# A change to a kernel

A Trainium2 kernel in raw Bass. Each change is traced through the code before it is run; then its result is given, and at the end why.

## The inputs

From the reference program:

~~~python
D_MODEL = 1024
BATCH = 1
SEQ = 256
DEPTH = 1
GRID_W = 64
CTX_LEN = 256
N_MIXERS = 2
N_HEADS = 16
HEAD_DIM = D_MODEL // N_HEADS
NA_MAX_ROWS = 8
NA_COLS = 16
POOL_SIZES = (2, 4, 8, 16)
N_POOL_GROUPS = len(POOL_SIZES)
POOL_GROUP_DIM = D_MODEL // N_POOL_GROUPS
N_EXPERTS = 32
TOP_K = 4
D_EXPERT = D_MODEL
SWIGLU_LIMIT = 7.0
SWIGLU_ALPHA = 1.702
RMS_EPS = 1e-6
N_ATTN_LAYERS = (DEPTH + N_MIXERS - 1) // N_MIXERS
N_POOL_LAYERS = DEPTH // N_MIXERS
kernel_name = 'hybrid_natten_pool_moe_dit'
_drawn_inputs = setup_inputs
def setup_inputs(seed: int = 0) -> dict:
    key = jax.random.key(seed)
    ks = jax.random.split(key, 20)
    f32 = jnp.float32
    D = D_MODEL
    nrm = lambda k, shape, s: jax.random.normal(k, shape, f32) * s
    return {
        'x': nrm(ks[0], (BATCH, SEQ, D), 1.0),
        'c': nrm(ks[1], (BATCH, D), 1.0),
        'ctx': nrm(ks[2], (BATCH, CTX_LEN, D), 1.0),
        'c_ctx': nrm(ks[3], (D,), 1.0),
        'ada_w': nrm(ks[4], (DEPTH, D, 6 * D), 0.5 * D ** -0.5),
        'ada_b': nrm(ks[5], (DEPTH, 6 * D), 0.02),
        'norm_g': 1.0 + nrm(ks[6], (DEPTH, 4, D), 0.05),
        'na_w_qkv': nrm(ks[7], (N_ATTN_LAYERS, D, 3 * D), D ** -0.5),
        'na_w_o': nrm(ks[8], (N_ATTN_LAYERS, D, D), D ** -0.5),
        'na_rpb': nrm(ks[9], (N_ATTN_LAYERS, N_HEADS, 2 * NA_MAX_ROWS - 1, 2 * NA_COLS - 1), 0.1),
        'pool_w': nrm(ks[10], (N_POOL_LAYERS, N_POOL_GROUPS, POOL_GROUP_DIM, POOL_GROUP_DIM), POOL_GROUP_DIM ** -0.5),
        'pool_b': nrm(ks[11], (N_POOL_LAYERS, N_POOL_GROUPS, POOL_GROUP_DIM), 0.02),
        'pool_scale': 1.0 + nrm(ks[12], (N_POOL_LAYERS, D), 0.1),
        'moe_w_router': nrm(ks[13], (DEPTH, D, N_EXPERTS), D ** -0.5),
        'moe_b_router': nrm(ks[14], (DEPTH, N_EXPERTS), 0.01),
        'moe_w_up': nrm(ks[15], (DEPTH, N_EXPERTS, D, 2 * D_EXPERT), D ** -0.5),
        'moe_b_up': nrm(ks[16], (DEPTH, N_EXPERTS, 2 * D_EXPERT), 0.02),
        'moe_w_down': nrm(ks[17], (DEPTH, N_EXPERTS, D_EXPERT, D), D_EXPERT ** -0.5),
        'moe_b_down': nrm(ks[18], (DEPTH, N_EXPERTS, D), 0.02),
    }
def setup_inputs(seed=0):
    import zlib
    import numpy as np
    out = dict(_drawn_inputs(seed))
    spreads = {}
    factors = {'na_rpb': 4.332, 'moe_b_up': 8.0, 'moe_b_down': 8.0, 'moe_b_router': 2.778}
    for name, (base, spread) in spreads.items():
        noise = np.random.default_rng([zlib.crc32(name.encode()), seed]).standard_normal(out[name].shape)
        drawn = base * np.exp(spread * noise) if base else spread * noise
        out[name] = __import__('jax').numpy.asarray(drawn.astype(out[name].dtype))
    for name, factor in factors.items():
        out[name] = (out[name] * factor).astype(out[name].dtype)
    return out
~~~

## The kernel

This version passes the check below. Parts that the changes do not touch are left out, as marked.

~~~python
from contextlib import ExitStack
import concourse.bass as bass
import numpy as np
from concourse import mybir
from concourse.alu_op_type import AluOpType as ALU
F32 = mybir.dt.float32
F32R = mybir.dt.float32r
BF16 = mybir.dt.bfloat16
I32 = mybir.dt.int32
ACT = mybir.ActivationFunctionType
AX = mybir.AxisListType
P = 128
D = 1024
TOK = 256
CTX = 256
KC = D // P
HEADS, HD = 16, 64
GRID_W, ROWS, WIN = 64, 4, 16
RPB_ROWS, RPB_COLS = 15, 31
E, TOPK = 32, 4
SLOTS = 64
TWICE = (6, 14, 22)
HALVES = (2, 4, 9, 11, 17, 19, 26, 28)
HALF_SLOTS = SLOTS // 2
SMALL_SHARE = TOK * TOPK * len(HALVES) // (E - 2)
MAX_EXTRA = SMALL_SHARE // (HALF_SLOTS + 1) + (TOK * TOPK - SMALL_SHARE) // (SLOTS + 1) + 1
SECOND = E - 1
FIXED_PLACES = E - 1
PLACE_OF = [p for p in range(FIXED_PLACES) for _ in range(2 if p in TWICE else 1)] + [FIXED_PLACES]
FIXED = len(PLACE_OF) - 1
NCOL = FIXED + 1 + MAX_EXTRA + 1
EPS = 1e-6
NEG = -1.0e30
NOT_A_LOGIT = -3.0e38
# ... lines 35 to 41 stand in the diff
def build(nc, x, c, ctx_in, c_ctx, ada_w, ada_b, norm_g, w_qkv, w_o, rpb, w_router, b_router,
          w_up, b_up, w_down, b_down, out):
    with ExitStack() as st:
# ... lines 45 to 51 left out
        pair = [st.enter_context(nc.psum_tensor(f"pair{i}", [P, 2, HALF], F32)) for i in range(4)]
        bank = [pair[i // 2][:, i % 2, :] for i in range(8)]
# ... lines 54 to 58 left out
        bias = tokens[:, :, :].rearrange("p a d -> p (a d)")[:, 0:BIAS_SLOTS * BIAS_ROWS * GRID_W].rearrange(
# ... lines 60 to 63 left out
        hT = hT_mem[:, :].rearrange("p (k t) -> p k t", k=KC)
# ... lines 65 to 69 left out
        q_mem = sb("q_mem", [P, KC * TOK])
        qT = q_mem[:, :].rearrange("p (k t) -> p k t", k=KC)
# ... lines 72 to 102 left out
        adab = sb("adab", [P, 3, HALF])
# ... lines 104 to 114 left out
        ident = sb("ident", [P, P])
        ones = sb("ones", [P, P])
        before = sb("before", [P, P])
# ... lines 118 to 123 left out
        condT = sb("condT", [P, KC, 32])
        gcol = sb("gcol", [P, 2 * KC])
        ada_rows = sb("ada_rows", [2 * KC, P])
        scol, hcol = sb("scol", [P, 4, 2, 2]), sb("hcol", [P, 4, 2, 2])
# ... lines 128 to 136 left out
        wr = sb("wr", [P, KC, E])
        br = sb("br", [P, E])
# ... lines 139 to 147 left out
        heavy, small_one, my_turn, twice, over, done = (tables[0:E, a:a + 1] for a in range(264, 270))
        middle_turn, heavy_lead, chosen_turn, upto, left, small_lead, at_half = (tables[0:E, a:a + 1] for a in range(272, 279))
# ... lines 150 to 155 left out
        zeros = sb("zeros", [1, P + HALF], BF16)
# ... lines 157 to 164 left out
        slot_in = [sem(f"slot_in{i}") for i in range(RING)]
        expert_in = [sem(f"expert_in{j}") for j in range(PER)]
        ring_free = sem("ring_free")
        split_step, x_split, ctx_high, ctx_split = sem("split_step"), sem("x_split"), sem("ctx_high"), sem("ctx_split")
        w_split, split_used = sem("w_split"), sem("split_used")
        in_g0, gcol_ready, cols_ready = sem("in_g0"), sem("gcol_ready"), sem("cols_ready")
        rowsT_done, mod_dve, mod_act = sem("rowsT_done"), sem("mod_dve"), sem("mod_act")
        in_c, in_adab, in_x, in_ctx = sem("in_c"), sem("in_adab"), sem("in_x"), sem("in_ctx")
        in_router, in_gain, in_res = sem("in_router"), sem("in_gain"), sem("in_res")
        in_bdown, in_bup, out_done = sem("in_bdown"), sem("in_bup"), sem("out_done")
        in_bias = [sem(f"in_bias{i}") for i in range(BIAS_SLOTS)]
        pool_step = sem("pool_step")
# ... lines 177 to 180 left out
        rows_ready, bc_done = sem("rows_ready"), sem("bc_done")
        bc_dve, bc_act = sem("bc_dve"), sem("bc_act")
        ssq_ready, ms_ready, rstd_ready = sem("ssq_ready"), sem("ms_ready"), sem("rstd_ready")
        mod_ready, tr_done, tr_act = sem("mod_ready"), sem("tr_done"), sem("tr_act")
        proj_done, proj_act, proj_dve = sem("proj_done"), sem("proj_act"), sem("proj_dve")
# ... lines 186 to 206 left out
        y_ready, y_split, slot_gates = sem("y_ready"), sem("y_split"), sem("slot_gates")
        lin_done, y_done = sem("lin_done"), sem("y_done")
        heavy_ready, heavy_counted, over_ready = sem("heavy_ready"), sem("heavy_counted"), sem("over_ready")
# ... lines 210 to 216 stand in the diff
            return (n + 8) % RING
        def tiles(b):
            rows = HALF_SLOTS if isinstance(b, int) and b < FIXED and PLACE_OF[b] in HALVES else SLOTS
            return P // rows, rows, D * rows // P
# ... lines 221 to 227 left out
                return late[:, :]
            return ring[:, 2 * i - 4:2 * i - 2, :].rearrange("p s n -> p (s n)")
        def proj_here(eng, i):
# ... lines 231 to 248 stand in the diff
            return ring[:, slot_of(n + i // 2), D * (i % 2):D * (i % 2) + D]
        def load_bias(eng, h):
            s = h % BIAS_SLOTS
            for half in range(2):
                first = (h * RPB_ROWS + 5 - half) * RPB_COLS + 15 - (GRID_W - 1)
                src = bass.AP(rpb.tensor, first, [[1, GRID_W], [RPB_COLS, BIAS_ROWS], [1, GRID_W]])
                dst = bias[64 * half:64 * half + 64, s, :]
                eng.dma_start(dst.rearrange("p (i c) -> p i c", i=BIAS_ROWS), src).then_inc(in_bias[s], 16)
        def number_of_blocks(eng):
# ... lines 258 to 264 stand in the diff
        BC_AT = [1, 3, 5, 7]
        ADA2_AT = 10
        block = st.enter_context(nc.Block())
# ... lines 268 to 288 stand in the diff
                src = source(n)
                dst = wchunk(n)
                if len(src.shape) == 3:
# ... lines 292 to 301 stand in the diff
                load_bias(sp, h)
            for n in range(ADA1, WO):
                load(n)
            for h in range(BIAS_SLOTS, HEADS):
                sp.wait_ge(bias_used, 2 * ((h - BIAS_SLOTS) // 2 + 1))
                load_bias(sp, h)
            for n in range(WO, EXP):
                load(n)
            up_2k = w_up[0].rearrange("e (j p k) n -> e j p (k n)", p=P, k=2)
            down_4k = w_down[0].rearrange("e (j p k) n -> e j p (k n)", p=P, k=4)
            def load_chunk(e, j, p):
                src = (up_2k[bass.ds(e, 1), j] if j < UPS else down_4k[bass.ds(e, 1), j - UPS])
                sp.dma_start(expert_chunk(p, j), src.rearrange("a p n -> (a p) n")).then_inc(expert_in[j], 16)
            def load_expert(e, p, chunks=range(PER)):
                for j in chunks:
                    sp.wait_ge(ring_free, EXP + PER * p + j - BUFS + 1)
                    sp.wait_ge(expert_in[j], 16 * p)
                    load_chunk(e, j, p)
            sp.wait_ge(ring_free, ADA2 + 1)
            sp.dma_start(bup, b_up[0]).then_inc(in_bup, 16)
            for j in range(3, PER):
                sp.wait_ge(ring_free, ADA2 + 2 * (j - 2) + 2)
                load_chunk(0, j, 0)
            sp.wait_ge(s_done, DUOS)
            load_chunk(0, 0, 0)
            sp.wait_ge(bias_used, DUOS)
            load_chunk(0, 1, 0)
            sp.wait_ge(bup_split, 1)
# ... lines 330 to 346 left out
            for t in range(2):
                for i in range(2):
                    h = slice(HALF * i, HALF * i + HALF)
                    sp.wait_ge(fin_ready, 2 * t + (i + 1))
                    sp.dma_start(out[0][P * t:P * t + P, h], tmp[:, t, h]).then_inc(out_done, 16)
            sp.wait_ge(out_done, 64)
        @block.gpsimd
        def _(pool):
            g = nc.gpsimd
            n = 0
            g.memset(ones[:, :], 1.0).then_inc(pool_step, 1)
            g.memset(ident[:, :], 0.0).then_inc(pool_step, 1)
# ... lines 359 to 362 left out
            pool.wait_ge(pool_step, 2)
# ... lines 364 to 371 left out
            g.affine_select(out=ident[:, :], in_=ident[:, :], compare_op=ALU.not_equal, fill=1.0, base=0,
# ... lines 373 to 375 left out
            def powers(k, cols):
                pool.wait_ge(ms_ready, k + 1)
# ... lines 378 to 388 stand in the diff
                       allow_small_or_imprecise_dtypes=True).then_inc(pool_step, 1)
            pool.wait_ge(pool_step, 4)
            g.iota(wmask[:, :], [[1, GRID_W]], base=0, channel_multiplier=0,
                   allow_small_or_imprecise_dtypes=True).then_inc(pool_step, 1)
            pool.wait_ge(pool_step, 5)
            g.tensor_scalar(qcol[:, :], qcol[:, :], -float(WIN // 2), 0.0, ALU.add, ALU.max).then_inc(pool_step, 1)
            pool.wait_ge(pool_step, 6)
            g.tensor_scalar(qcol[:, :], qcol[:, :], float(GRID_W - WIN), 0.0, ALU.min, ALU.add).then_inc(pool_step, 1)
            pool.wait_ge(pool_step, 7)
            g.tensor_scalar(wmask[:, :], wmask[:, :], qcol[:, 0:1], None, ALU.subtract).then_inc(pool_step, 1)
            pool.wait_ge(pool_step, 8)
            g.tensor_scalar(wtmp[:, 0, :], wmask[:, :], 0.0, NEG, ALU.is_lt, ALU.mult).then_inc(pool_step, 1)
            g.tensor_scalar(wtmp[:, 1, :], wmask[:, :], float(WIN - 1), NEG, ALU.is_gt, ALU.mult).then_inc(pool_step, 1)
# ... lines 402 to 407 stand in the diff
                                h_high[j][:, :, TOK:2 * TOK], ALU.subtract).then_inc(ctx_split, 1)
            def gain_row(i):
                if i == 1:
                    pool.wait_ge(split_used, 24)
                else:
                    pool.wait_ge(bc_dve, 2 * i - 2)
                pool.dma_start(gain, norm_g[0][i:i + 1, :].to_broadcast([P, D])).then_inc(in_gain, 16)
            def mask_bias(h):
# ... lines 416 to 418 left out
                g.tensor_tensor(rows8, rows8, wmask[:, :].unsqueeze(1).to_broadcast([P, BIAS_ROWS, GRID_W]),
                                ALU.add).then_inc(bias_ready, 1)
# ... lines 421 to 433 left out
            for k in range(2, 6):
                powers(k, 1)
            powers(6, 1)
            powers(7, 1)
        @block.scalar
        def _(sc):
            s = nc.scalar
            sc.dma_start(crow[0:KC, :], c.rearrange("a (k p) -> (a k) p", p=P)).then_inc(in_c, 16)
            sc.dma_start(crow[KC:2 * KC, :], c_ctx.rearrange("(k p) -> k p", p=P)).then_inc(in_c, 16)
            sc.dma_start(grow[0:KC, :], norm_g[0][0:1, :].rearrange("a (k p) -> (a k) p", p=P)).then_inc(in_g0, 16)
# ... lines 444 to 450 stand in the diff
            sc.wait_ge(cond_ready, 1)
# ... lines 452 to 478 stand in the diff
            def take_shift2(i):
                sc.wait_ge(bc_done, 2 + i + 1)
                s.activation(shift2[:, HALF * i:HALF * i + HALF], bank[7][:, :], ACT.Copy).then_inc(bc_act, 1)
            def softmax_exp(m):
# ... lines 483 to 485 left out
                for j in range(2):
                    s.activation(probs[2 * (m % 2) + j], pair[m % 2][:, j, :], ACT.Exp, bias=nmax[:, m % 2, j:j + 1],
                                 accum_out=psum_p[:, m % 2, j:j + 1]).then_inc(exp_ready, 1)
            def take_probsT(m):
                sc.wait_ge(pT_done, m + 1)
                if m >= 2:
                    sc.wait_ge(o_done, m - 1)
                a = 2 * (m % 2)
# ... lines 494 to 500 stand in the diff
                    sc.dma_start(ada_rows[k:k + 4, :], adab[row:row + 1, g, :].rearrange("a (m p) -> a m p", p=P)).then_inc(in_rows, 16)
            for m in range(DUOS):
# ... lines 503 to 507 left out
                if m - 2 in BC_AT[2:]:
                    take_shift2(BC_AT.index(m - 2) - 2)
# ... lines 510 to 512 left out
            def take_exp_gate(t):
                sc.wait_ge(exp_gate_in, t + 1)
                s.activation(small[:, 8 + t, :], small[:, t, :], ACT.Exp, bias=nmax[:, 0, t:t + 1]).then_inc(exp_gate, 1)
            def take_x1T(t, half):
                i = 2 * t + half
                sc.wait_ge(x1T_done, i + 1)
                s.activation(x1T[:, 4 * half:4 * half + 4, P * t:P * t + P], bank[i][:, :].rearrange("p (k t) -> p k t", k=4),
                             ACT.Copy).then_inc(x1T_ready, 1)
            def take_part_logit(t):
                sc.wait_ge(part_logit_done, t + 1)
                s.activation(part_logit[:, t, :], bank[4 + 2 * t][:, 0:P], ACT.Copy).then_inc(part_logit_ready, 1)
# ... lines 524 to 588 left out
        def _(ve):
# ... lines 590 to 599 left out
            ve.wait_ge(pool_step, 2)
# ... lines 601 to 603 left out
            def make_turns():
# ... lines 605 to 609 left out
                while b <= FIXED:
# ... lines 611 to 614 left out
                    else:
                        while end <= FIXED and turns[PLACE_OF[end]] - end == turns[PLACE_OF[b]] - b:
                            end += 1
                        d.tensor_scalar(turn[:, b:end], block_no[:, b:end], float(turns[PLACE_OF[b]] - b), None, ALU.add)
                    b = end
                d.tensor_scalar(number[:, :], pmod[0:E, :], 1.0, None, ALU.add)
                d.tensor_scalar(last_one[:, :], pmod[0:E, :], float(SECOND), None, ALU.is_equal)
                step(d.tensor_scalar(middle[:, :], pmod[0:E, :], float(SECOND), None, ALU.is_lt))
                for p in TWICE:
                    b = PLACE_OF.index(p) + 1
                    d.memset(turn_rank[:, b:b + 1], -float(SLOTS))
                step(d.scalar_tensor_tensor(middle[:, :], pmod[0:E, :], 0.0, middle[:, :], ALU.is_gt, ALU.mult))
# ... lines 627 to 633 stand in the diff
                for t in range(2 * part, 2 * part + 2):
# ... lines 635 to 663 stand in the diff
                h = hT[:, 2 * j:2 * j + 2, 0:TOK]
                step(d.tensor_copy(h_high[j][:, :, 0:TOK], h))
                d.tensor_tensor(hT_low[:, 2 * j:2 * j + 2, 0:TOK], h, h_high[j][:, :, 0:TOK], ALU.subtract).then_inc(x_split, 1)
            def high_ctx(j):
                ve.wait_ge(mod_dve, 4 + j + 1)
# ... lines 669 to 713 stand in the diff
                ve.wait_ge(bc_done, i + 1)
                h = slice(HALF * i, HALF * i + HALF)
                d.tensor_tensor(gate1[:, h], bank[7][:, :], gain[:, h], ALU.mult).then_inc(bc_dve, 1)
            def scores(m):
# ... lines 718 to 721 left out
                sl, b0 = pair[m % 2][:, :, 0:256], 2 * p % BIAS_SLOTS
                d.tensor_tensor(sl, sl, bias[:, b0:b0 + 2, 2 * GRID_W * (1 - t):2 * GRID_W * (1 - t) + 256], ALU.add).then_inc(bias_used, 1)
# ... lines 724 to 732 left out
            def take_o(p):
                ve.wait_ge(o_done, 2 * p + 2)
                d.tensor_copy(by_row(oT[:, p, :]), backwards(bank[6][:, 0:TOK])).then_inc(o_ready, 1)
# ... lines 736 to 937 left out
            def finish(t):
                ve.wait_ge(gated, t + 1)
                ve.wait_ge(rstd_ready, 7 + t)
                for i in range(2):
                    h = slice(HALF * i, HALF * i + HALF)
                    d.scalar_tensor_tensor(tmp[:, t, h], tmp[:, t, h], rstd[:, 6 + t, 0:1], x1[:, t, h],
                                           ALU.mult, ALU.add).then_inc(fin_ready, 1)
# ... lines 945 to 953 left out
        def _(pe):
            mm, tr = nc.tensor.matmul, nc.tensor.transpose
# ... lines 956 to 958 left out
            tr(bank[1][:, 2 * KC:4 * KC], grow, ident[0:2 * KC, 0:2 * KC])
            tr(bank[1][:, 0:2 * KC], csig, ident[0:2 * KC, 0:2 * KC]).then_inc(c_T, 1)
            pe.wait_ge(cond_ready, 2)
            def idle_products(dst, count):
                for _ in range(count):
                    mm(dst[:, 0:P], ident[:, :], ident[:, :], start=True, stop=True)
            def transpose_tokens(i):
# ... lines 966 to 1020 stand in the diff
                    elif k == KC - 1:
                        last.then_inc(proj_done, 1)
            def score(m):
# ... lines 1024 to 1026 left out
                for j in range(2):
                    p0 = HD * j
                    last = mm(pair[m % 2][:, j, :], qT[p0:p0 + HD, p, P * t:P * t + P], kT[p0:p0 + HD, p, :],
# ... lines 1030 to 1039 left out
            def mix(m):
# ... lines 1041 to 1044 left out
                for kc in range(4):
                    for j in range(2):
                        h = 2 * p + j
# ... lines 1048 to 1055 stand in the diff
            for m in range(DUOS):
                if m == ADA2_AT:
                    pe.wait_ge(bc_act, 2)
                    ada(2, 7)
                if m >= 1:
                    transpose_probs(m - 1)
                if m + 2 < DUOS:
                    score(m + 2)
# ... lines 1064 to 1070 stand in the diff
                    else:
                        pe.wait_ge(bc_act, 1)
                    broadcast(1, BC1[i:i + 1], [7])
                if m >= 2:
                    mix(m - 2)
# ... lines 1076 to 1082 stand in the diff
            pe.wait_ge(o_ready, HEADS // 2)
            for t in range(2):
                for i in range(2):
                    for k in range(KC):
                        if t == 0 and i == 0 and k % 2 == 0:
                            chunk_here(pe, WO + k // 2)
                        if t == 1 and i == 1 and k == 0:
                            pe.wait_ge(wr_ready, 1)
                        last = mm(bank[4 + 2 * t + i][:, :], oT[:, k, P * t:P * t + P],
                                  wpair(WO, k)[:, HALF * i:HALF * i + HALF], start=k == 0, stop=k == KC - 1)
                        if t == 1 and i == 1 and k % 2 == 1:
                            last.then_inc(ring_free, 1)
# ... lines 1095 to 1098 left out
            mm(bank[3][:, 0:E], ones[:, :], wr_sum, start=True, stop=True).then_inc(logit0_done, 1)
# ... lines 1100 to 1131 left out
            def gather(b, frees=False):
                parts, rows, cols = tiles(b)
# ... lines 1134 to 1141 left out
            def transpose_xe(b):
                pe.wait_ge(xe_ready, b + 1)
                for j in range(KC // tiles(b)[0]):
                    c0 = 2 * P * (j // 2) + j % 2
# ... lines 1146 to 1196 left out
            def block_step(b, p, is_first=False, is_again=False, is_last=True):
                parts, rows, cols = tiles(b)
                def up_out(half, n):
                    out_ = bank[half][rows * n:rows * n + rows, 0:cols]
                    return out_ if parts == 2 else out_.rearrange("p (c j) -> p c j", j=2)
                def up_columns(w, half, n):
                    c0 = D * half + HALF * (n if parts == 2 else n // 2)
# ... lines 1204 to 1284 left out
                for k in range(KC):
                    half, j = k // 4, k % 4
# ... lines 1287 to 1291 left out
                    for n in range(parts):
                        c0 = cols * n % HALF
# ... lines 1294 to 1328 left out
~~~

## The check

Each version is built for the chip and then run in the instruction-level simulator with its race detector on. The run must end, and the outputs must be finite and agree with the reference within bounds. A version can fail by a data race, a semaphore race, a deadlock, NaN or inf, wrong values, a read of memory that it has not written, or a refusal by the build. The simulator fills memory that was never written with NaN and refuses most reads of bytes that still belong to an earlier tile.

## Change 1, to the kernel above

~~~diff
--- before.py
+++ after.py
@@ -35,7 +35,11 @@
 LIMIT, ALPHA = 7.0, 1.702
 HALF = 512
 RING = 12
-ADA0, QK, VV, ADA1, ADA2, WO, EXP = 0, 8, 16, 20, 28, 36, 40
+ADA0, KK, VV, ADA1, ADA2, WO, EXP = 0, 12, 16, 20, 28, 36, 40
+QQ = (4, 9, 10, 11)
+ADA0_CHUNKS = ((0, 1, 2, 3), (5, 6, 7, 8))
+ADA0_FREED = (4, 9)
+Q_BANK = 4
 PER, UPS = 6, 4
 BUFS = 9
 BIAS_SLOTS, BIAS_ROWS = 10, 6
@@ -210,7 +214,8 @@
         part_done, acc_done = sem("part_done"), sem("acc_done")
         gated, fin_ready = sem("gated"), sem("fin_ready")
         def chunk_here(eng, n):
-            eng.wait_ge(slot_in[n % RING], 16 * (n // RING + 1))
+            twice = n % RING in ADA0_CHUNKS[0] + ADA0_CHUNKS[1]
+            eng.wait_ge(slot_in[n % RING], 16 * (n // RING + 1 + twice))
         def expert_chunk_here(eng, p, j):
             eng.wait_ge(expert_in[j], p * 16 + 16)
         def slot_of(n):
@@ -231,18 +236,25 @@
             if i % 8 == 7:
                 eng.wait_ge(split_used, i + 1)
             else:
-                eng.wait_ge(proj_done, i + 1 - i // 8)
+                eng.wait_ge(proj_done, KC // 2 + i - 8 + 1 - (i - 8) // 8)
+        def q_bank(b):
+            return bank[Q_BANK + b][:, :]
+        def step_chunk(s):
+            return (QQ[s // 2] if s < KC else KK + (s - KC) // 2)
         def step_columns(s):
-            what, k = s // KC, s % KC
-            if what < 2:
-                return slot_of(QK + k), slice(D * what, D * what + D)
-            return slot_of(VV + k // 2), slice(D * (k % 2), D * (k % 2) + D)
+            return slot_of(step_chunk(s)), slice(D * (s % 2), D * (s % 2) + D)
         def token_rows(src):
             return src[0].rearrange("(t p) d -> p t d", p=P)
         def by_row(t):
             return t.rearrange("p (r c) -> p r c", c=GRID_W)
         def backwards(t):
             return by_row(t)[:, :, ::-1]
+        def two_rows(b):
+            return by_row(q_mem[:, HALF * b:HALF * b + HALF])
+        def ada_row(k):
+            return 2 * (k // 4) + k % 2
+        def ada_group(k):
+            return k // 2 % 2
         def wchunk(n):
             return ring[:, slot_of(n), :]
         def wpair(n, i):
@@ -258,7 +270,7 @@
             eng.wait_ge(tables_ready, 1)
             return eng.value_load(total_i[0:1, 0:1], min_val=FIXED + 1, max_val=FIXED + 1 + MAX_EXTRA)
         LAST_BANKS = ((6, 7), (0, 1))
-        TR_BANK = [2 + i % 6 for i in range(8)]
+        TR_BANK = [2, 3, 4, 5, 2, 3, 2, 3]
         BC1 = [(0, 0), (0, 1), (0, 2), (0, 3)]
         DUOS = HEADS
         MASK_AT = [5 + i for i in range(HEADS - BIAS_SLOTS)]
@@ -268,21 +280,24 @@
         @block.sync
         def _(sp):
             ada_k = ada_w[0].rearrange("(k p) n -> k p n", p=P)
-            qkv_k = w_qkv[0].rearrange("(k p) n -> k p n", p=P)
-            v_2k = w_qkv[0].rearrange("(j k p) n -> j p k n", p=P, k=2)
+            qkv_2k = w_qkv[0].rearrange("(j k p) n -> j p k n", p=P, k=2)
             wo_2k = w_o[0].rearrange("(j k p) n -> j p k n", p=P, k=2)
             def source(n):
-                if n < QK:
-                    return ada_k[n - ADA0, :, 0:2048]
-                if n < VV:
-                    return qkv_k[n - QK, :, 0:2048]
+                if n in QQ:
+                    return qkv_2k[QQ.index(n), :, :, 0:D]
                 if n < ADA1:
-                    return v_2k[n - VV, :, :, 2048:3072]
+                    what = 1 + (n - KK) // 4
+                    return qkv_2k[(n - KK) % 4, :, :, D * what:D * what + D]
                 if n < ADA2:
                     return ada_k[n - ADA1, :, 2048:4096]
                 if n < WO:
                     return ada_k[n - ADA2, :, 4096:6144]
                 return wo_2k[n - WO, :, :, :]
+            def load_half_of_modulation(half, i):
+                n = ADA0_CHUNKS[half][i]
+                for k in range(2):
+                    src = ada_k[2 * i + k, :, 0:2 * D].rearrange("p (s c) -> p s c", s=2)[:, :, HALF * half:HALF * half + HALF]
+                    sp.dma_start(wpair(n, k).rearrange("p (s c) -> p s c", s=2), src).then_inc(slot_in[n % RING], 16)
             def load(n):
                 if n >= RING:
                     sp.wait_ge(ring_free, n - RING + 1)
@@ -292,10 +307,16 @@
                     dst = dst.rearrange("p (k n) -> p k n", k=2)
                 sp.dma_start(dst, src).then_inc(slot_in[n % RING], 16)
             sp.dma_start(tokens[:, 0:2, :], token_rows(x)).then_inc(in_x, 16)
-            for n in range(4):
-                load(n)
+            for i in range(4):
+                load_half_of_modulation(0, i)
+            load(QQ[0])
+            load(QQ[1])
+            for i in range(4):
+                load_half_of_modulation(1, i)
+            load(QQ[2])
             sp.dma_start(tokens[:, 2:4, :], token_rows(ctx_in)).then_inc(in_ctx, 16)
-            for n in range(4, ADA1):
+            load(QQ[3])
+            for n in range(KK, ADA1):
                 load(n)
             sp.wait_ge(tr_done, 8)
             for h in range(BIAS_SLOTS):
@@ -378,11 +399,8 @@
                 g.tensor_tensor(rstd[:, k, 0:cols], ms[:, k, 0:cols], neghalf[:, 0:1].to_broadcast([P, cols]),
                                 ALU.pow).then_inc(rstd_ready, 1)
             powers(0, 2)
-            powers(1, 2)
-            pool.dma_start(wr[:, :, :], w_router[0].rearrange("(k p) e -> p k e", p=P)).then_inc(in_router, 16)
-            pool.dma_start(br[:, :], b_router[0:1, :].to_broadcast([P, E])).then_inc(in_router, 16)
             pool.wait_ge(consts, 9)
-            pool.wait_ge(rstd_ready, 2)
+            pool.wait_ge(rstd_ready, 1)
             for j in range(2):
                 pool.wait_ge(pool_step, 2 + j)
                 g.iota(qcol[64 * j:64 * j + 64, :], [[0, 1]], base=GRID_W - 1, channel_multiplier=-1,
@@ -402,6 +420,9 @@
             pool.wait_ge(pool_step, 10)
             g.tensor_tensor(wmask[:, :], wtmp[:, 0, :], wtmp[:, 1, :], ALU.add).then_inc(pool_step, 1)
             pool.wait_ge(pool_step, 11)
+            powers(1, 2)
+            pool.dma_start(wr[:, :, :], w_router[0].rearrange("(k p) e -> p k e", p=P)).then_inc(in_router, 16)
+            pool.dma_start(br[:, :], b_router[0:1, :].to_broadcast([P, E])).then_inc(in_router, 16)
             for j in range(4):
                 pool.wait_ge(ctx_high, j + 1)
                 g.tensor_tensor(hT_low[:, 2 * j:2 * j + 2, TOK:2 * TOK], hT[:, 2 * j:2 * j + 2, TOK:2 * TOK],
@@ -444,7 +465,12 @@
             sc.dma_start(grow[KC:2 * KC, :], norm_g[0][2:3, :].rearrange("a (k p) -> (a k) p", p=P)).then_inc(in_g0, 16)
             sc.wait_ge(adab_zero, 1)
             for r in range(2):
-                sc.dma_start(adab[r:r + 97:32, :, :], ada_b[0].rearrange("(g j n) -> j g n", g=3, j=4)).then_inc(in_adab, 16)
+                b0 = ada_b[0][0:2 * D].rearrange("(s x j n) -> s j x n", s=2, x=2, j=2)
+                for kind in range(2):
+                    at = r + 64 * kind
+                    sc.dma_start(adab[at:at + 33:32, 0, :].rearrange("j (x n) -> j x n", x=2), b0[kind]).then_inc(in_adab, 16)
+            for r in range(2):
+                sc.dma_start(adab[r:r + 97:32, 1:3, :], ada_b[0][2 * D:6 * D].rearrange("(g j n) -> j g n", g=2, j=4)).then_inc(in_adab, 16)
             sc.wait_ge(in_c, 32)
             s.activation(csig, crow, ACT.Sigmoid).then_inc(c_sig, 1)
             sc.wait_ge(c_T, 1)
@@ -452,27 +478,42 @@
             s.activation(gcol[:, :], bank[1][:, 2 * KC:4 * KC], ACT.Copy).then_inc(gcol_ready, 1)
             s.activation(condT[:, :, 0:2], bank[1][:, 0:2 * KC].rearrange("p (r k) -> p k r", r=2),
                          ACT.Copy).then_inc(cond_ready, 1)
-            for t in range(4):
-                sc.wait_ge(in_x if t < 2 else in_ctx, 16)
+            def squares(t):
                 s.activation(kT_mem[:, D * t:D * t + D], tokens[:, t, :], ACT.Square,
                              accum_out=ssq[:, t:t + 1]).then_inc(ssq_ready, 1)
-            for i in range(8):
+            def take_tokens(i):
                 sc.wait_ge(tr_done, i + 1)
                 t, k0 = i // 2, 4 * (i % 2)
                 s.activation(hT[:, k0:k0 + 4, P * t:P * t + P], bank[TR_BANK[i]][:, :].rearrange("p (k t) -> p k t", k=4),
                              ACT.Copy).then_inc(tr_act, 1)
+            def modulate_odd(part, chunks):
+                for k in chunks:
+                    h = hT[:, k, TOK * part:TOK * part + TOK]
+                    s.activation(h, h, ACT.Identity, bias=hcol[:, ada_row(k), ada_group(k), part:part + 1],
+                                 scale=scol[:, ada_row(k), ada_group(k), part:part + 1]).then_inc(mod_act, 1)
+            sc.wait_ge(in_x, 16)
+            squares(0)
+            squares(1)
+            for i in range(4):
+                take_tokens(i)
+            sc.wait_ge(tr_act, 4)
             sc.wait_ge(cols_ready, 4)
+            modulate_odd(0, (1, 3))
+            sc.wait_ge(cols_ready, 8)
+            modulate_odd(0, (5, 7))
+            sc.wait_ge(in_ctx, 16)
+            squares(2)
+            squares(3)
+            for i in range(4, 8):
+                take_tokens(i)
             sc.wait_ge(tr_act, 8)
-            for part in range(2):
-                for k in range(1, KC, 2):
-                    h = hT[:, k, TOK * part:TOK * part + TOK]
-                    s.activation(h, h, ACT.Identity, bias=hcol[:, k % 4, k // 4, part:part + 1],
-                                 scale=scol[:, k % 4, k // 4, part:part + 1]).then_inc(mod_act, 1)
-            for i in range(0, 24, 2):
+            modulate_odd(1, range(1, KC, 2))
+            for b in range(0, KC // 2, 2):
+                sc.wait_ge(proj_done, b + 1)
+                s.activation(two_rows(b), backwards(q_bank(b)), ACT.Copy, scale=HD ** -0.5).then_inc(proj_act, 1)
+            for i in range(8, 24, 2):
                 proj_here(sc, i)
-                if i < 8:
-                    s.activation(by_row(qT[:, i, :]), backwards(bank[i % 8][:, 0:TOK]), ACT.Copy, scale=HD ** -0.5).then_inc(proj_act, 1)
-                elif i < 16:
+                if i < 16:
                     s.activation(kT[:, i - 8, :], bank[i % 8][:, :], ACT.Copy).then_inc(proj_act, 1)
                 else:
                     s.activation(v[:, (i - 16) // 2, 0:HALF], bank[i % 8][:, :], ACT.Copy).then_inc(proj_act, 1)
@@ -494,7 +535,7 @@
                 s.activation(probsT[:, a:a + 2, :, :].rearrange("p u k t -> p (u k t)"),
                              pair[2][:, :, :].rearrange("p u c -> p (u c)"), ACT.Copy).then_inc(pT_ready, 1)
             def turn_rows(g, first_row):
-                sc.wait_ge(rows_ready, g + 1)
+                sc.wait_ge(rows_ready, g + 2)
                 for j in range(2):
                     row = first_row + 32 * j
                     k = KC * (g - 1) + 4 * j
@@ -627,7 +668,7 @@
             make_turns()
             def mean_squares(k, src, cols):
                 d.tensor_scalar(ms[:, k, 0:cols], src, 1.0 / D, EPS, ALU.mult, ALU.add).then_inc(ms_ready, 1)
-            for part in range(2):
+            def norm_tokens(part):
                 ve.wait_ge(ssq_ready, 2 * part + 2)
                 mean_squares(part, ssq[:, 2 * part:2 * part + 2], 2)
                 ve.wait_ge(rstd_ready, part + 1)
@@ -635,29 +676,30 @@
                     d.tensor_scalar(tokens[:, t, :], tokens[:, t, :], rstd[:, part, t % 2:t % 2 + 1], None,
                                     ALU.mult).then_inc(mod_ready, 1)
             def take_rows(g):
-                ve.wait_ge(ring_free, (ADA0, ADA1, ADA2)[g] + KC)
-                if g == 0:
-                    ve.wait_ge(in_adab, 32)
-                else:
-                    ve.wait_ge(rowsT_done if g == 1 else bc_done, (1, 4)[g - 1])
-                b = (0, 7, 7)[g]
+                ve.wait_ge(ring_free, (ADA1, ADA2)[g - 1] + KC)
+                ve.wait_ge(rowsT_done if g == 1 else bc_done, (2, 4)[g - 1])
                 rows = adab[:, g, :]
-                d.tensor_tensor(rows, bank[b][:, :], rows, ALU.add).then_inc(rows_ready, 1)
-            take_rows(0)
-            ve.wait_ge(gcol_ready, 1)
-            ve.wait_ge(rowsT_done, 1)
-            cols = bank[1][:, :].rearrange("p (m j s) -> p m j s", m=4, j=4)
-            gains = gcol[:, 0:KC].rearrange("p (j m) -> p m j", m=4)
-            for part in range(2):
-                d.scalar_tensor_tensor(scol[:, :, :, part], cols[:, :, 2:4, part], 1.0, gains, ALU.add, ALU.mult).then_inc(cols_ready, 1)
-                d.tensor_copy(hcol[:, :, :, part], cols[:, :, 0:2, part]).then_inc(cols_ready, 1)
-            ve.wait_ge(cols_ready, 4)
-            ve.wait_ge(tr_act, 8)
-            def modulate_even(part, chunks=range(0, KC, 2)):
+                d.tensor_tensor(rows, bank[7][:, :], rows, ALU.add).then_inc(rows_ready, 1)
+            def take_columns(half):
+                n = slice(TOK * half, TOK * half + TOK)
+                ve.wait_ge(ring_free, ADA0_FREED[half])
+                ve.wait_ge(in_adab, 96)
+                d.tensor_tensor(adab[:, 0, n], bank[0][:, n], adab[:, 0, n], ALU.add).then_inc(rows_ready, 1)
+                if half == 0:
+                    ve.wait_ge(gcol_ready, 1)
+                ve.wait_ge(rowsT_done, half + 1)
+                m = slice(2 * half, 2 * half + 2)
+                cols = bank[1][:, n].rearrange("p (m j s) -> p m j s", m=2, j=4)
+                gains = gcol[:, 4 * half:4 * half + 4].rearrange("p (j m) -> p m j", m=2)
+                for part in range(2):
+                    d.scalar_tensor_tensor(scol[:, m, :, part], cols[:, :, 2:4, part], 1.0, gains, ALU.add, ALU.mult).then_inc(cols_ready, 1)
+                    d.tensor_copy(hcol[:, m, :, part], cols[:, :, 0:2, part]).then_inc(cols_ready, 1)
+                ve.wait_ge(cols_ready, 4 * half + 4)
+            def modulate_even(part, chunks):
                 for k in chunks:
                     h = hT[:, k, TOK * part:TOK * part + TOK]
-                    d.tensor_scalar(h, h, scol[:, k % 4, k // 4, part:part + 1], hcol[:, k % 4, k // 4, part:part + 1],
-                                    ALU.mult, ALU.add).then_inc(mod_dve, 1)
+                    d.tensor_scalar(h, h, scol[:, ada_row(k), ada_group(k), part:part + 1],
+                                    hcol[:, ada_row(k), ada_group(k), part:part + 1], ALU.mult, ALU.add).then_inc(mod_dve, 1)
             def split_x(j):
                 ve.wait_ge(mod_dve, j + 1)
                 ve.wait_ge(mod_act, j + 1)
@@ -669,45 +711,58 @@
                 ve.wait_ge(mod_act, 4 + j + 1)
                 d.tensor_copy(h_high[j][:, :, TOK:2 * TOK], hT[:, 2 * j:2 * j + 2, TOK:2 * TOK]).then_inc(ctx_high, 1)
             def split_weights(s):
-                if s < 8:
-                    chunk_here(ve, QK + s)
-                elif s >= 16 and s % 2 == 0:
-                    chunk_here(ve, VV + (s - 16) // 2)
+                if s % 2 == 0:
+                    chunk_here(ve, step_chunk(s))
                 if s >= 2:
                     ve.wait_ge(split_used, s - 1)
                 slot, cols = step_columns(s)
                 w = ring[:, slot, cols]
                 step(d.tensor_copy(w_high[s % 2], w))
                 d.tensor_tensor(ring_low[:, slot, cols], w, w_high[s % 2], ALU.subtract).then_inc(w_split, 1)
+            def take_queries():
+                for b in range(1, KC // 2, 2):
+                    ve.wait_ge(proj_done, b + 1)
+                    d.tensor_scalar(two_rows(b), backwards(q_bank(b)), HD ** -0.5, None, ALU.mult).then_inc(proj_dve, 1)
             def take_projections(what):
                 for i in range(8 * what + 1, 8 * what + 8, 2):
                     proj_here(ve, i)
-                    if what == 0:
-                        d.tensor_scalar(by_row(qT[:, i, :]), backwards(bank[i % 8][:, 0:TOK]), HD ** -0.5, None, ALU.mult).then_inc(proj_dve, 1)
-                    elif what == 1:
+                    if what == 1:
                         d.tensor_copy(kT[:, i - 8, :], bank[i % 8][:, :]).then_inc(proj_dve, 1)
                     else:
                         d.tensor_copy(v[:, (i - 16) // 2, HALF:D], bank[i % 8][:, :]).then_inc(proj_dve, 1)
+            norm_tokens(0)
+            take_columns(0)
+            ve.wait_ge(tr_act, 4)
             modulate_even(0, (0, 2))
             split_x(0)
             ve.wait_ge(pool_step, 11)
             split_weights(0)
             split_x(1)
             split_weights(1)
+            split_weights(2)
+            split_weights(3)
+            take_columns(1)
             modulate_even(0, (4, 6))
             split_x(2)
             split_x(3)
-            split_weights(2)
-            modulate_even(1)
-            split_weights(3)
-            for j in range(4):
+            split_weights(4)
+            split_weights(5)
+            norm_tokens(1)
+            split_weights(6)
+            split_weights(7)
+            ve.wait_ge(tr_act, 8)
+            modulate_even(1, range(0, KC, 2))
+            high_ctx(0)
+            split_weights(8)
+            for j in range(1, 4):
                 high_ctx(j)
-                split_weights(4 + j)
-            for what in range(1, 3):
-                split_weights(8 * what)
-                take_projections(what - 1)
-                for k in range(1, KC):
-                    split_weights(8 * what + k)
+            take_queries()
+            for k in range(1, KC):
+                split_weights(8 + k)
+            split_weights(16)
+            take_projections(1)
+            for k in range(1, KC):
+                split_weights(16 + k)
             take_projections(2)
             def make_gate1(i):
                 ve.wait_ge(in_gain, 16)
@@ -966,55 +1021,99 @@
                 t, k0 = i // 2, 4 * (i % 2)
                 pe.wait_ge(mod_ready, t + 1)
                 if i >= 6:
-                    pe.wait_ge(tr_act, i - 5)
+                    pe.wait_ge(tr_act, i - 1)
                 for j in range(4):
                     last = tr(bank[TR_BANK[i]][:, P * j:P * j + P], tokens[:, t, P * (k0 + j):P * (k0 + j) + P], ident[:, :])
                 last.then_inc(tr_done, 1)
             def ada(g, b):
                 for k in range(KC):
-                    n = (ADA0, ADA1, ADA2)[g] + k
+                    n = (ADA1, ADA2)[g - 1] + k
                     chunk_here(pe, n)
                     for j in range(4):
                         last = mm(bank[b][32 * j:32 * j + 32, :], condT[:, k, :], wchunk(n)[:, HALF * j:HALF * j + HALF],
                                   start=k == 0, stop=k == KC - 1)
                     last.then_inc(ring_free, 1)
-                    if g == 0:
-                        for i in {3: (0, 1), 4: (2, 3), 6: (4, 5), 7: (6, 7)}.get(k, ()):
-                            transpose_tokens(i)
+            def ada_half(half, pairs):
+                for i in pairs:
+                    n = ADA0_CHUNKS[half][i]
+                    chunk_here(pe, n)
+                    for k in (2 * i, 2 * i + 1):
+                        for j in range(4):
+                            c0 = D * (k % 2) + TOK * j
+                            last = mm(bank[0][32 * j:32 * j + 32, TOK * half:TOK * half + TOK], condT[:, k, :],
+                                      wchunk(n)[:, c0:c0 + TOK], start=k == 0, stop=k == KC - 1)
+                    last.then_inc(ring_free, 1)
+            def turn_columns(half):
+                pe.wait_ge(rows_ready, half + 1)
+                for m in (2 * half, 2 * half + 1):
+                    last = tr(bank[1][:, P * m:P * m + P], adab[:, 0, P * m:P * m + P], ident[:, :])
+                last.then_inc(rowsT_done, 1)
             def broadcast(g, jobs, banks):
                 for (r, j), b in zip(jobs, banks):
                     mm(bank[b][:, :], sel[32 * j:32 * j + 32, r, :], adab[32 * j:32 * j + 32, g, :],
                        start=True, stop=True).then_inc(bc_done, 1)
-            ada(0, 0)
-            pe.wait_ge(rows_ready, 1)
-            for m in range(4):
-                last = tr(bank[1][:, P * m:P * m + P], adab[:, 0, P * m:P * m + P], ident[:, :])
-            last.then_inc(rowsT_done, 1)
-            idle_products(bank[0], 16)
-            for s in range(24):
-                what, k = s // KC, s % KC
+            ada_half(0, (0, 1, 2))
+            for i in range(4):
+                transpose_tokens(i)
+            ada_half(0, (3,))
+            turn_columns(0)
+            idle_products(bank[0][:, TOK:HALF], 8)
+            def parts_of(s):
+                k = s % KC
                 pe.wait_ge(w_split, s + 1)
-                if what == 0:
+                if s < KC:
                     pe.wait_ge(x_split, k // 2 + 1)
-                elif what == 1:
+                elif s < 2 * KC:
                     pe.wait_ge(ctx_split, k // 2 + 1)
                 slot, cols = step_columns(s)
                 w_parts = ring_low[:, slot, cols], w_high[s % 2], w_high[s % 2]
                 h_parts = h_high[k // 2][:, k % 2, :], h_high[k // 2][:, k % 2, :], hT_low[:, k, :]
+                return list(enumerate(zip(w_parts, h_parts)))
+            def query_step(k, tiles=range(KC)):
+                parts = parts_of(k)
+                if k == 0:
+                    pe.wait_ge(tr_act, 4)
+                    for b in range(KC // 2):
+                        mm(q_bank(b), zeros[:, 0:P], zeros[:, P:P + HALF], start=True, stop=False)
+                for i in tiles:
+                    for part, (w, h) in parts:
+                        last = mm(q_bank(i // 2)[:, TOK * (i % 2):TOK * (i % 2) + TOK], w[:, P * i:P * i + P], h[:, 0:TOK],
+                                  start=False, stop=False)
+                        if part == 0 and i == KC - 1 and k % 2 == 1:
+                            last.then_inc(ring_free, 1)
+                    if i == KC - 1:
+                        last.then_inc(split_used, 1)
+                    if k == KC - 1 and i % 2 == 1:
+                        mm(q_bank(i // 2), zeros[:, 0:P], zeros[:, P:P + HALF], start=False, stop=True).then_inc(proj_done, 1)
+            for k in range(3):
+                query_step(k)
+            ada_half(1, range(4))
+            query_step(3, (0, 1))
+            turn_columns(1)
+            query_step(3, range(2, KC))
+            for k in range(4, 7):
+                query_step(k)
+            for i in range(4, 8):
+                transpose_tokens(i)
+            query_step(7)
+            for s in range(KC, 3 * KC):
+                what, k = s // KC, s % KC
+                parts = parts_of(s)
                 for i in range(8):
-                    n = 8 * what + i
-                    if what > 0 and k == 0:
-                        pe.wait_ge(proj_act if n % 2 == 0 else proj_dve, (n - 8) // 2 + 1)
-                    for part, (w, h) in enumerate(zip(w_parts, h_parts)):
-                        if what < 2:
-                            cols = TOK * (what + 1)
-                            out_, left, right = bank[i][:, 0:cols], w[:, P * i:P * i + P], h[:, 0:cols]
+                    if k == 0 and what == 1 and i >= Q_BANK:
+                        b = i - Q_BANK
+                        pe.wait_ge(proj_act if b % 2 == 0 else proj_dve, b // 2 + 1)
+                    elif k == 0 and what == 2:
+                        pe.wait_ge(proj_act if i % 2 == 0 else proj_dve, 2 + i // 2 + 1)
+                    for part, (w, h) in parts:
+                        if what == 1:
+                            out_, left, right = bank[i][:, :], w[:, P * i:P * i + P], h
                         else:
                             t, j = i // 2, i % 2
                             out_, left, right = bank[i][:, :], h[:, P * t:P * t + P], w[:, HALF * j:HALF * j + HALF]
                         last = mm(out_, left, right,
                                   start=k == 0 and part == 0, stop=k == KC - 1 and part == 2)
-                        if part == 0 and i == 7 and (what == 1 or (what == 2 and k % 2 == 1)):
+                        if part == 0 and i == 7 and k % 2 == 1:
                             last.then_inc(ring_free, 1)
                     if i == 7:
                         last.then_inc(split_used, 1)
@@ -1048,8 +1147,8 @@
                         last = mm(bank[6][HD * j:HD * j + HD, P * t:P * t + P], v[:, kc, HD * h:HD * h + HD],
                                   probsT[:, 2 * (m % 2) + j, kc, :], start=kc == 0, stop=kc == 3)
                 last.then_inc(o_done, 1)
-            pe.wait_ge(proj_act, 12)
-            pe.wait_ge(proj_dve, 12)
+            pe.wait_ge(proj_act, 10)
+            pe.wait_ge(proj_dve, 10)
             score(0)
             score(1)
             ada(1, 7)
@@ -1064,7 +1163,7 @@
                 if m in BC_AT:
                     i = BC_AT.index(m)
                     if i == 0:
-                        pe.wait_ge(rows_ready, 2)
+                        pe.wait_ge(rows_ready, 3)
                         pe.wait_ge(dve_step, 1)
                     elif i < 3:
                         pe.wait_ge(bc_dve, i)
@@ -1076,7 +1175,7 @@
             transpose_probs(DUOS - 1)
             mix(DUOS - 2)
             mix(DUOS - 1)
-            pe.wait_ge(rows_ready, 3)
+            pe.wait_ge(rows_ready, 4)
             broadcast(2, BC1, range(4))
             pe.wait_ge(in_rows, 64)
             tr(bank[7][:, 0:2 * KC], ada_rows[:, :], ident[0:2 * KC, 0:2 * KC]).then_inc(colsT_done, 1)
~~~

### Trace

1. Hunks in the diff's order.
- Constants: `KK`, `QQ`, `ADA0_CHUNKS` renumber ring chunks 0..15; `ADA0_FREED` and `Q_BANK` are new.
- `chunk_here`: a `twice` term on `slot_in`.
- Helpers: `proj_here`, `q_bank`, `step_chunk`, `two_rows`, `ada_row`, `ada_group`; `TR_BANK` uses banks 2-5.
- sync: modulation weights in two column halves, two DMAs a chunk; Q, K, V chunks each hold two k rows.
- gpsimd: `powers(1, 2)` and the router DMAs move behind the mask work.
- scalar: `adab` bias layout for group 0; token halves taken separately; queries taken from banks 4 and 6.
- vector: `take_columns`, `norm_tokens`, a new order, `take_queries`.
- tensor: `ada_half`, `turn_columns`, `query_step`, the K/V loop; `rows_ready`, `proj_act` and `proj_dve` thresholds.

2. Do the ring counts agree? Chunks 0-3 and 5-8 receive two DMAs, so chunk 0 needs 32, and `16 * (n // RING + 1 + twice)` gives 32. Chunk 12 needs 48 and gets 48; chunk 36 has 2+1+1+1 loads, 80, and the formula gives 16*(3+1+1)=80. Chunk 4 gives 16 and chunk 16 gives 32. Each wait asks for the full total, so partial DMA increments cannot satisfy it.

3. `load(n)` waits `ring_free >= n-11`, so releases must follow chunk order. PE: `ada_half(0, (0, 1, 2))` gives 3, `(3,)` gives 4, query k=1 frees chunk 4 (5), `ada_half(1)` frees 5-8 (9), then k=3, 5, 7 free 9, 10, 11 (12). K adds 4 and V adds 4, total 20 = `ADA1`. `ADA0_FREED = (4, 9)` matches. A query release sits on part 0 of tile 7 at odd k, the last read of `ring_low` in that chunk. In the split call `query_step(3, (0, 1))` neither `ring_free` nor `split_used` fires; the second call fires both once.

4. Is the modulation layout right? The loaded pair holds s*512+c, with feature 512*half+c. `c0 = D*(k%2)+TOK*j` puts shift in j=0,1 and scale in j=2,3. Chunk k of the features is 4*half+2*j+m, so the `scol` row is 2*half+m and the group is j. `ada_row(5)=3` and `ada_group(5)=0`: 5 = 4+0+1, correct. `ada_row(6)=2`, group 1: 4+2+0, correct. The gains, `(j m)` over `gcol[:, 4*half:...]`, follow the same order. The bias view `(s x j n)` with x=2, j=2 puts feature x*512+j*256+n at partition 32j+64s+r, column x*256+n, as the products do. There are four DMAs plus two, 96, which is the wait. Groups 1 and 2 keep their old order.

5. Bank 0 holds two groups in disjoint columns. The Trainium skill's PSUM page says a starting product clears written-bits over the whole bank for its quadrants, not data. Half 0 is complete before half 1 or the idle products start, so no partial sum is lost. DVE's read of half 0 ends before `rows_ready` 1, which `turn_columns(0)` awaits ahead of the idle products. For half 1 DVE waits `ring_free` 9; PE meanwhile touches only bank 4, then waits `rows_ready` 2. The bank is free for K afterwards.

6. Bank 1: transposes of half 0 follow `cond_ready` 2, behind ACT's reads of the conditioning columns. Transposes of half 1 follow `rows_ready` 2, which DVE issues after `take_columns(0)` has waited `cols_ready` 4. K's first write to bank 1 needs `w_split` 9, behind DVE's wait on `cols_ready` 8. That closes it.

7. Transposes: i=0..3 use banks 2-5. The query opening waits `tr_act` 4, so banks 4 and 5 are drained, and banks 2 and 3 are free for i=4 and 5. For i=6 the wait is `tr_act` 5 (i=4 taken), for i=7 it is 6. K writes banks 2 and 3 after `ctx_split` 1, which depends through Pool and DVE on `tr_act` 8.

8. Do two query tiles sharing one bank erase each other? Each bank is opened by one zero product over 512 columns with `start=True`; everything after has `start=False`, so bits are set in both halves and all 24 products per tile accumulate. The closing zero product follows the odd tile and increments `proj_done`: four in all. Who writes `zeros`? Its fill is in left-out lines and the tensor already exists; PE has waited `w_split` 1, behind DVE's whole prologue and `pool_step` 11. A fill in either engine's prologue is covered as far as those waits reach; the printed lines show no later one.

9. Projection counts. K emits 7 `proj_done`, reaching 11. `proj_here(8)` asks 4+1=5; 14 asks 11; 16 asks 4+8+1-1=12; 15 asks `split_used` 16. Takes: two queries, four K and four V per engine, 10, the new final threshold. K at i=4..7 asks 1 or 2 of the proper engine; V at i=0 asks `proj_act` 3 (first K take) and at i=7 `proj_dve` 6. `two_rows(b)` is eight rows of 64 covering k=2b and 2b+1, matching the bank's halves and the per-row reversal.

10. Could the new order lock? DVE `take_columns(1)` needs `ring_free` 9, hence query steps 0-2, which need splits 0-2 and `x_split` 2, all issued earlier. Query k=3 needs split 3, also earlier. PE at `turn_columns(1)` gets `rows_ready` 2 from that same call. Query 4 needs `x_split` 3: DVE after `cols_ready` 8, ACT after the same. Split 6 needs `split_used` 5 and follows `norm_tokens(1)`; that needs `ssq_ready` 4 (ACT after `modulate_odd(0, (5, 7))`) and `rstd_ready` 2 (Pool after its masks). Transposes 4-7 follow query 6, and split 7 needs only `split_used` 6. DVE then waits `tr_act` 8, which PE reaches without query 7. Split 8 needs `split_used` 7. K tile 4 waits for ACT's query take, K tile 5 for DVE's, which follows `high_ctx(3)` and nothing PE still owes beyond query 7. The sync queue issues the context load before any `ring_free` wait, so it cannot hold up squares 2 and 3.

11. Buffers: `w_high[s % 2]` is rewritten after `split_used` s-1, covering step s-2. `mod_dve` and `mod_act` reach 4 each before part 1, so `high_ctx(j)` thresholds 5..8 hold. For k=1 and k=3 ACT reads `scol` row 1, and DVE writes rows 2-3 only after `split_x(1)` has waited `mod_act` 2; the bytes are disjoint too. Squares 2 and 3 write the upper half of `kT_mem` later than before; K takes come later on ACT and DVE through `proj_done` and `split_used`, a chain that includes them. Aliases in left-out declarations cannot be judged from here.

12. `rows_ready` now has 2 from the columns, then 3 and 4: `turn_rows` waits g+2, the broadcasts 3 and 4. `take_rows(1)` waits `rowsT_done` 2, the new total. Moving Pool's router DMAs only delays `in_router`; `rstd_ready` 1 suits the single earlier power.

13. No step leaves a fault standing. The riskiest new access is the shared query bank, with accumulation into two column halves; it is closed by the single zero opening after `tr_act` 4 and the close that feeds `proj_done`. Remaining doubt lies in the unseen fill of `zeros` and unseen aliases. The forecast is that the version passes.

Verdict before the run: it passes the check (chance of passing: 83 in 100).

### Result

The version passed the check. It also gave the right result on a Trainium2 chip.

## Why change 1 passed

A near version deadlocked:

~~~text
DeadlockException: Deadlock detected!
simulate(): machine quiescent with 18 timeline(s) still parked — deadlock:
  core 0 I-1797: parked on SemWait { wait: SyncWait { sync_type: semaphore, id: 164, ant_name: Some("ms_ready"), wait_mode: sem_ge_imm, wait_value: Some(2), wait_reg: None }, receive_overhead_ns: 35 }
  core 0 I-1967: parked on SemWait { wait: SyncWait { sync_type: semaphore, id: 167, ant_name: Some("tr_done"), wait_mode: sem_ge_imm, wait_value: Some(5), wait_reg: None }, receive_overhead_ns: 8 }
[cut]
~~~

From that version to this one:

~~~diff
--- before.py
+++ after.py
@@ -400,9 +400,6 @@
                                 ALU.pow).then_inc(rstd_ready, 1)
             powers(0, 2)
-            powers(1, 2)
-            pool.dma_start(wr[:, :, :], w_router[0].rearrange("(k p) e -> p k e", p=P)).then_inc(in_router, 16)
-            pool.dma_start(br[:, :], b_router[0:1, :].to_broadcast([P, E])).then_inc(in_router, 16)
             pool.wait_ge(consts, 9)
-            pool.wait_ge(rstd_ready, 2)
+            pool.wait_ge(rstd_ready, 1)
             for j in range(2):
                 pool.wait_ge(pool_step, 2 + j)
@@ -424,4 +421,7 @@
             g.tensor_tensor(wmask[:, :], wtmp[:, 0, :], wtmp[:, 1, :], ALU.add).then_inc(pool_step, 1)
             pool.wait_ge(pool_step, 11)
+            powers(1, 2)
+            pool.dma_start(wr[:, :, :], w_router[0].rearrange("(k p) e -> p k e", p=P)).then_inc(in_router, 16)
+            pool.dma_start(br[:, :], b_router[0:1, :].to_broadcast([P, E])).then_inc(in_router, 16)
             for j in range(4):
                 pool.wait_ge(ctx_high, j + 1)
@@ -736,4 +736,5 @@
             modulate_even(0, (0, 2))
             split_x(0)
+            ve.wait_ge(pool_step, 11)
             split_weights(0)
             split_x(1)
@@ -747,5 +748,4 @@
             split_weights(4)
             split_weights(5)
-            ve.wait_ge(pool_step, 11)
             norm_tokens(1)
             split_weights(6)
~~~

The order most easily broken is that between gpsimd and vector. `norm_tokens(1)` now comes late on vector, and its `mean_squares` gives the second `ms_ready`. In this version gpsimd runs `powers(0, 2)`, waits `rstd_ready` 1, does the mask work up to `pool_step` 11, and only then runs `powers(1, 2)`. Vector can therefore pass `ve.wait_ge(pool_step, 11)` before `split_weights(0)` while owing gpsimd, of the signals in the printed lines, only the first `ms_ready`; the lines that raise `consts` are left out.

The near version kept `powers(1, 2)` ahead of the masks and put vector's `pool_step` 11 wait directly before `norm_tokens(1)`. Gpsimd waited for `ms_ready` 2, vector for mask steps behind that wait: a cycle. The message's I-1797, parked on `ms_ready` 2, is likely that gpsimd wait. I-1967, parked on `tr_done` 5, is likely scalar's `take_tokens(4)`, whose transposes need the `mod_ready` that `norm_tokens(1)` gives. The vector end of the cycle comes from the code; the printed part of the message does not show it.

The kernel before the change ran both halves in `for part in range(2)`, ahead of its `pool_step` 11 wait, so the early `powers(1, 2)` was harmless there. The deciding rule comes from the code: each queue runs in order, and no wait may stand before an instruction that its own signal depends on. The version also gave the right result on the chip.

The trace in hindsight. The forecast was right. Step 10 decided it: it followed `norm_tokens(1)` to `rstd_ready` 2 and noted "Pool after its masks", and step 12 accepted the single earlier power. Neither weighed vector's `pool_step` 11 wait against that order, the one cycle the near version exhibits; step 13 ranked the shared query bank as riskiest instead. Step 8 on the fill of `zeros` and step 11 on aliases rested on left-out lines; the pass and the right chip result leave no sign of a fault in either.

To carry over. When one half of a loop is moved later on one engine, list every engine that waits for that half's signal and check that nothing queued behind such a wait is needed before the moved half.
